# Projection units interleaved with the index-score matmuls: one more filler unit, and how the filler pieces are scheduled

A Trainium2 kernel in raw Bass, reviewed for correctness before it was run.

## The reference

~~~python
import math
import jax, jax.numpy as jnp
from jax import lax
import numpy as np
D_MODEL = 1024
BATCH = 1
SEQ = 1024
DEPTH = 1
DEC_BATCH = 1
DEC_SEQ = 32
PAST_LEN = 1024
CHUNK = 64
Q_BLOCK = 128
HEAD_DIM = 64
FOX_HEADS = 8
DSA_HEADS = 8
DSA_KV_HEADS = 2
IDX_HEADS = 4
IDX_DIM = 64
IDX_TOPK_MAX = 256
ROPE_THETA = 500000.0
ROT_DIM = HEAD_DIM // 4
FOX_WIDTH = FOX_HEADS * HEAD_DIM
DSA_WIDTH = DSA_HEADS * HEAD_DIM
DSA_KV_WIDTH = DSA_KV_HEADS * HEAD_DIM
MIX_WIDTH = FOX_WIDTH + DSA_WIDTH
D_FF = -(-8 * D_MODEL // (3 * 256)) * 256
ALPHA = (2 * DEPTH) ** 0.25
BETA = (8 * DEPTH) ** -0.25
LN_EPS = 1e-5
FORGET_BIAS_INIT = 3.0
IN_SIZES = (FOX_WIDTH, FOX_WIDTH, FOX_WIDTH, FOX_HEADS,
            DSA_WIDTH, DSA_KV_WIDTH, DSA_KV_WIDTH, IDX_HEADS * IDX_DIM, IDX_DIM, IDX_HEADS)
IN_WIDTH = sum(IN_SIZES)
IN_VALUE_PARTS = (2, 6)
kernel_name = "fox_dsa_hybrid_stream_step"
def layer_norm(x, g, b):
    xf = x.astype(jnp.float32)
    mu = jnp.mean(xf, -1, keepdims=True)
    var = jnp.mean(jnp.square(xf - mu), -1, keepdims=True)
    return ((xf - mu) * lax.rsqrt(var + LN_EPS) * g + b).astype(x.dtype)
def rope_tables(positions):
    half = ROT_DIM // 2
    inv_freq = ROPE_THETA ** (-jnp.arange(half, dtype=jnp.float32) * 2.0 / ROT_DIM)
    ang = positions.astype(jnp.float32)[:, None] * inv_freq[None, :]
    return jnp.cos(ang), jnp.sin(ang)
def partial_rope(x, cos, sin):
    half = ROT_DIM // 2
    x1, x2 = x[..., :half], x[..., half:ROT_DIM]
    cos = cos.astype(x.dtype)
    sin = sin.astype(x.dtype)
    return jnp.concatenate([x1 * cos - x2 * sin, x2 * cos + x1 * sin, x[..., ROT_DIM:]], axis=-1)
def project_inputs(x, positions, w_in, b_forget):
    B, S, _ = x.shape
    points, acc = [], 0
    for size in IN_SIZES[:-1]:
        acc += size
        points.append(acc)
    fq, fk, fv, ff, dq, dk, dv, iq, ik, iw = jnp.split(x @ w_in, points, axis=-1)
    cos, sin = rope_tables(positions)
    c4, s4 = cos[None, :, None, :], sin[None, :, None, :]
    fox_q = fq.reshape(B, S, FOX_HEADS, HEAD_DIM)
    fox_k = fk.reshape(B, S, FOX_HEADS, HEAD_DIM)
    fox_v = fv.reshape(B, S, FOX_HEADS, HEAD_DIM)
    fox_logf = jax.nn.log_sigmoid((ff + b_forget).astype(jnp.float32))
    dsa_q = partial_rope(dq.reshape(B, S, DSA_HEADS, HEAD_DIM), c4, s4)
    dsa_k = partial_rope(dk.reshape(B, S, DSA_KV_HEADS, HEAD_DIM), c4, s4)
    dsa_v = dv.reshape(B, S, DSA_KV_HEADS, HEAD_DIM)
    idx_q = partial_rope(iq.reshape(B, S, IDX_HEADS, IDX_DIM), c4, s4)
    idx_k = partial_rope(ik, cos[None], sin[None])
    return fox_q, fox_k, fox_v, fox_logf, dsa_q, dsa_k, dsa_v, idx_q, idx_k, iw
def fox_prompt(q, k, v, logf):
    B, S, H, Dh = q.shape
    ct = jnp.cumsum(logf, axis=1).transpose(0, 2, 1)
    kpos = jnp.arange(S)
    scale = Dh ** -0.5
    def block(i):
        start = i * Q_BLOCK
        qb = lax.dynamic_slice_in_dim(q, start, Q_BLOCK, axis=1)
        cq = lax.dynamic_slice_in_dim(ct, start, Q_BLOCK, axis=2)
        s = jnp.einsum('bqhd,bshd->bhqs', qb, k).astype(jnp.float32) * scale
        s = s + cq[..., None] - ct[:, :, None, :]
        qpos = start + jnp.arange(Q_BLOCK)
        s = jnp.where(kpos[None, :] <= qpos[:, None], s, -jnp.inf)
        p = jax.nn.softmax(s, axis=-1).astype(v.dtype)
        return jnp.einsum('bhqs,bshd->bqhd', p, v)
    out = lax.map(block, jnp.arange(S // Q_BLOCK))
    return jnp.moveaxis(out, 0, 1).reshape(B, S, H * Dh)
def fox_sample(q, k_new, v_new, lf_new, k_past, v_past, lf_past):
    B, T, H, Dh = q.shape
    P = k_past.shape[1]
    k = jnp.concatenate([k_past, k_new], axis=1)
    v = jnp.concatenate([v_past, v_new], axis=1)
    lp = lf_past.astype(jnp.float32)
    d_past = lax.cumsum(lp, axis=1, reverse=True) - lp
    c_new = jnp.cumsum(lf_new.astype(jnp.float32), axis=1)
    key_bias = jnp.concatenate([d_past, -c_new], axis=1)
    s = jnp.einsum('bqhd,bshd->bhqs', q, k).astype(jnp.float32) * Dh ** -0.5
    s = s + c_new.transpose(0, 2, 1)[..., None] + key_bias.transpose(0, 2, 1)[:, :, None, :]
    kpos = jnp.arange(P + T)
    qpos = P + jnp.arange(T)
    s = jnp.where(kpos[None, :] <= qpos[:, None], s, -jnp.inf)
    p = jax.nn.softmax(s, axis=-1).astype(v.dtype)
    return jnp.einsum('bhqs,bshd->bqhd', p, v).reshape(B, T, H * Dh)
def gathered_attention(q, k, v, idx, valid):
    B, Q, H, Dh = q.shape
    KVH = k.shape[2]
    gather = jax.vmap(lambda t, i: t[i])
    ks = gather(k, idx)
    vs = gather(v, idx)
    qg = q.reshape(B, Q, KVH, H // KVH, Dh)
    s = jnp.einsum('bqhgd,bqnhd->bqhgn', qg, ks).astype(jnp.float32) * Dh ** -0.5
    s = jnp.where(valid[:, :, None, None, :], s, -jnp.inf)
    p = jax.nn.softmax(s, axis=-1).astype(v.dtype)
    return jnp.einsum('bqhgn,bqnhd->bqhgd', p, vs).reshape(B, Q, H * Dh)
def dsa_select_attend(q, iq, iw, q_pos, k, v, ik, k_pos, top_k):
    logits = jnp.einsum('bqhd,bsd->bqhs', iq, ik)
    score = jnp.einsum('bqh,bqhs->bqs', iw, jax.nn.relu(logits)).astype(jnp.float32)
    q_chunk = q_pos // CHUNK
    adm = (k_pos[None, :] // CHUNK) <= q_chunk[:, None]
    score = jnp.where(adm[None], score, -jnp.inf)
    _, idx = lax.top_k(score, top_k)
    valid = (k_pos[idx] // CHUNK) <= q_chunk[None, :, None]
    return gathered_attention(q, k, v, idx, valid)
def dsa_prompt(q, iq, iw, k, v, ik, top_k):
    B, S = q.shape[:2]
    kpos = jnp.arange(S)
    def block(i):
        start = i * Q_BLOCK
        sl = lambda t: lax.dynamic_slice_in_dim(t, start, Q_BLOCK, axis=1)
        return dsa_select_attend(sl(q), sl(iq), sl(iw), start + jnp.arange(Q_BLOCK), k, v, ik, kpos, top_k)
    out = lax.map(block, jnp.arange(S // Q_BLOCK))
    return jnp.moveaxis(out, 0, 1).reshape(B, S, -1)
def post_sublayers(x, mix, ln1_g, ln1_b, w_gate, w_up, w_down, ln2_g, ln2_b):
    h = layer_norm(ALPHA * x + mix, ln1_g, ln1_b)
    f = (jax.nn.silu(h @ w_gate) * (h @ w_up)) @ w_down
    return layer_norm(ALPHA * h + f, ln2_g, ln2_b)
def setup_inputs(seed: int = 0) -> dict:
    key = jax.random.key(seed)
    ks = jax.random.split(key, 20)
    f32 = jnp.float32
    n = lambda k, s: jax.random.normal(k, s, f32)
    x_prompt = n(ks[0], (BATCH, SEQ, D_MODEL))
    x_sample = n(ks[1], (DEC_BATCH, DEC_SEQ, D_MODEL))
    cache_fox_k = n(ks[2], (DEPTH, DEC_BATCH, PAST_LEN, FOX_HEADS, HEAD_DIM))
    cache_fox_v = n(ks[3], (DEPTH, DEC_BATCH, PAST_LEN, FOX_HEADS, HEAD_DIM)) * BETA
    cache_fox_logf = jax.nn.log_sigmoid(FORGET_BIAS_INIT + n(ks[4], (DEPTH, DEC_BATCH, PAST_LEN, FOX_HEADS)))
    cache_dsa_k = n(ks[5], (DEPTH, DEC_BATCH, PAST_LEN, DSA_KV_HEADS, HEAD_DIM))
    cache_dsa_v = n(ks[6], (DEPTH, DEC_BATCH, PAST_LEN, DSA_KV_HEADS, HEAD_DIM)) * BETA
    cache_idx_k = n(ks[7], (DEPTH, DEC_BATCH, PAST_LEN, IDX_DIM))
    col_scale = jnp.concatenate([jnp.full((sz,), BETA if i in IN_VALUE_PARTS else 1.0, f32)
                                 for i, sz in enumerate(IN_SIZES)])
    w_in = n(ks[8], (DEPTH, D_MODEL, IN_WIDTH)) * D_MODEL ** -0.5 * col_scale
    b_forget = FORGET_BIAS_INIT + 0.5 * n(ks[9], (DEPTH, FOX_HEADS))
    w_out = n(ks[10], (DEPTH, MIX_WIDTH, D_MODEL)) * MIX_WIDTH ** -0.5 * BETA
    ln1_g = 1.0 + 0.05 * n(ks[11], (DEPTH, D_MODEL))
    ln1_b = 0.02 * n(ks[12], (DEPTH, D_MODEL))
    w_gate = n(ks[13], (DEPTH, D_MODEL, D_FF)) * D_MODEL ** -0.5
    w_up = n(ks[14], (DEPTH, D_MODEL, D_FF)) * D_MODEL ** -0.5 * BETA
    w_down = n(ks[15], (DEPTH, D_FF, D_MODEL)) * D_FF ** -0.5 * BETA
    ln2_g = 1.0 + 0.05 * n(ks[16], (DEPTH, D_MODEL))
    ln2_b = 0.02 * n(ks[17], (DEPTH, D_MODEL))
    return {"x_prompt": x_prompt, "x_sample": x_sample,
            "cache_fox_k": cache_fox_k, "cache_fox_v": cache_fox_v, "cache_fox_logf": cache_fox_logf,
            "cache_dsa_k": cache_dsa_k, "cache_dsa_v": cache_dsa_v, "cache_idx_k": cache_idx_k,
            "w_in": w_in, "b_forget": b_forget, "w_out": w_out, "ln1_g": ln1_g, "ln1_b": ln1_b,
            "w_gate": w_gate, "w_up": w_up, "w_down": w_down, "ln2_g": ln2_g, "ln2_b": ln2_b}
def reference(x_prompt, x_sample, cache_fox_k, cache_fox_v, cache_fox_logf, cache_dsa_k, cache_dsa_v,
              cache_idx_k, w_in, b_forget, w_out, ln1_g, ln1_b, w_gate, w_up, w_down, ln2_g, ln2_b):
    S = x_prompt.shape[1]
    T = x_sample.shape[1]
    P = cache_fox_k.shape[2]
    topk_prompt = min(IDX_TOPK_MAX, S // 4)
    topk_sample = min(IDX_TOPK_MAX, (P + T) // 4)
    pos_p = jnp.arange(S)
    pos_s = P + jnp.arange(T)
    kpos_s = jnp.arange(P + T)
    yp, ys = x_prompt, x_sample
    p_st = [[] for _ in range(6)]
    s_st = [[] for _ in range(6)]
    for l in range(DEPTH):
        fq, fk, fv, flf, dq, dk, dv, iq, ik, iw = project_inputs(yp, pos_p, w_in[l], b_forget[l])
        fox_o = fox_prompt(fq, fk, fv, flf)
        dsa_o = dsa_prompt(dq, iq, iw, dk, dv, ik, topk_prompt)
        mix = jnp.concatenate([fox_o, dsa_o], axis=-1) @ w_out[l]
        yp = post_sublayers(yp, mix, ln1_g[l], ln1_b[l], w_gate[l], w_up[l], w_down[l], ln2_g[l], ln2_b[l])
        for lst, arr in zip(p_st, (fk, fv, flf, dk, dv, ik)):
            lst.append(arr)
        gq, gk, gv, glf, eq, ek, ev, jq, jk, jw = project_inputs(ys, pos_s, w_in[l], b_forget[l])
        fox_s = fox_sample(gq, gk, gv, glf, cache_fox_k[l], cache_fox_v[l], cache_fox_logf[l])
        k_all = jnp.concatenate([cache_dsa_k[l], ek], axis=1)
        v_all = jnp.concatenate([cache_dsa_v[l], ev], axis=1)
        ik_all = jnp.concatenate([cache_idx_k[l], jk], axis=1)
        dsa_s = dsa_select_attend(eq, jq, jw, pos_s, k_all, v_all, ik_all, kpos_s, topk_sample)
        mix_s = jnp.concatenate([fox_s, dsa_s], axis=-1) @ w_out[l]
        ys = post_sublayers(ys, mix_s, ln1_g[l], ln1_b[l], w_gate[l], w_up[l], w_down[l], ln2_g[l], ln2_b[l])
        for lst, arr in zip(s_st, (gk, gv, glf, ek, ev, jk)):
            lst.append(arr)
    p_fox_k, p_fox_v, p_fox_logf, p_dsa_k, p_dsa_v, p_idx_k = [jnp.stack(a, axis=0) for a in p_st]
    s_fox_k, s_fox_v, s_fox_logf, s_dsa_k, s_dsa_v, s_idx_k = [jnp.stack(a, axis=0) for a in s_st]
    return (yp, ys, p_fox_k, p_fox_v, p_fox_logf, p_dsa_k, p_dsa_v, p_idx_k,
            s_fox_k, s_fox_v, s_fox_logf, s_dsa_k, s_dsa_v, s_idx_k)
_drawn_inputs = setup_inputs
def setup_inputs(seed=0):
    import zlib
    import numpy as np
    out = dict(_drawn_inputs(seed))
    spreads = {}
    factors = {'cache_fox_k': 2.694,
     'cache_fox_logf': 8.0,
     'cache_dsa_k': 3.407,
     'cache_idx_k': 3.069,
     'ln1_b': 2.841,
     'ln2_b': 2.88}
    for name, (base, spread) in spreads.items():
        noise = np.random.default_rng([zlib.crc32(name.encode()), seed]).standard_normal(out[name].shape)
        drawn = base * np.exp(spread * noise) if base else spread * noise
        out[name] = __import__('jax').numpy.asarray(drawn.astype(out[name].dtype))
    for name, factor in factors.items():
        out[name] = (out[name] * factor).astype(out[name].dtype)
    return out
~~~

## The kernel before

This version passed the check below.

Parts that the change does not touch are left out, as marked.

~~~python
import concourse.bass as bass
from concourse import mybir
F32 = mybir.dt.float32
F32R = mybir.dt.float32r
BF16 = mybir.dt.bfloat16
FP16 = mybir.dt.float16
I32 = mybir.dt.int32
I8 = mybir.dt.int8
I16 = mybir.dt.int16
U16 = mybir.dt.uint16
ALU = mybir.AluOpType
ACT = mybir.ActivationFunctionType
P = 128
D = 1024
KD = D // P
SEQ, NEW, PAST = 1024, 32, 1024
ROWS = SEQ + NEW
NT = SEQ // P
TILES = [(t, t * P, P) for t in range(NT)] + [(NT, SEQ, NEW)]
KEYS_S = PAST + NEW
HD = 64
FOX_H, DSA_H, KV_H, IDX_H = 8, 8, 2, 4
ROT = HD // 4
HALF = ROT // 2
CHUNK = 64
TOPK = 256
D_FF = -(-8 * D // (3 * 256)) * 256
ALPHA = 2.0 ** 0.25
LN_EPS = 1e-5
SCALE = HD ** -0.5
BIG = 1e30
LOWEST = -3e38
C_FQ, C_FK, C_FV = 0, 512, 1024
C_FF = 1536
C_DQ = C_FF + FOX_H
C_DK = C_DQ + DSA_H * HD
C_DV = C_DK + KV_H * HD
C_IQ = C_DV + KV_H * HD
C_IK = C_IQ + IDX_H * HD
C_IW = C_IK + HD
IN_WIDTH = C_IW + IDX_H
TC = ROWS // 3
NCH = 3
SEG = []
# ... lines 45 to 49 left out
SCORES = _at + KEYS_S
NSEG = len(SEG)
ON_DVE = [(3, 2), (4, 0)]
ON_ACT = [(6,), (5, 1)]
COL = {j: i for i, j in enumerate(j for part in range(2) for j in ON_DVE[part] + ON_ACT[part])}
SETS = [slice(0, 3), slice(3, NSEG)]
ACT_COLS = [slice(2, 3), slice(5, 7)]
N_ACT = sum(len(x) for x in ON_ACT)
BITS = 16
# ... lines 59 to 71 left out
def build(nc, d):
# ... lines 73 to 100 left out
    c["scale_rows"] = nc.dram_tensor("scale_rows", (2 * NT * KV_H, BH * P), F32, kind="Internal").ap()
    c["loaded"] = [nc.alloc_semaphore(f"loaded{i}") for i in range(NT + 1)]
    c["loaded_at"] = [0] * (NT + 1)
    d["down_a"] = nc.dram_tensor("down_a", (7, NB, P, 4 * P), F32, kind="Internal").ap()
    d["down_w"] = nc.dram_tensor("down_w", (4, NB, P, 4 * P), F32, kind="Internal").ap()
    d["kept"] = nc.dram_tensor("kept_rows", (4, P, D), F32, kind="Internal").ap()
    for name in ("stacked_even", "stacked_odd", "kb_loaded0", "c_done", "bias_stored", "lf_loaded"):
        c[name] = nc.alloc_semaphore("fox_" + name)
    project(nc, d, c)
    c["loaded_at"] = [x + 48 * (k < KD) for k, x in enumerate(c["loaded_at"])]
    for name in ("dsa_k_loaded", "wo_hi_done", "wo_lo_done", "mT_hi_done", "mT_lo_done"):
        c[name] = nc.alloc_semaphore(name)
    fox(nc, d, c)
    dsa(nc, d, c)
    c["loaded_at"] = [x + (48, 48, 48, 32, 32, 16, 16, 16, 16)[i] for i, x in enumerate(c["loaded_at"])]
    mix_and_ffn(nc, d, c)
IX = (IDX_H + 1) * HD
GROUPS = [("ix", [(C_IQ, IX + IDX_H), (C_FF, FOX_H)], False),
          ("dq", [(C_DQ, 256)], False), ("fv", [(C_FV, 256)], False),
          ("dq", [(C_DQ + 256, 256)], False), ("fv", [(C_FV + 256, 256)], False),
          ("dkv", [(C_DK, 256)], False),
          ("fk", [(C_FK, 256)], True), ("fk", [(C_FK + 256, 256)], True),
          ("fq", [(C_FQ, 256)], True), ("fq", [(C_FQ + 256, 256)], True)]
NG = len(GROUPS)
FK = [g[0] for g in GROUPS].index("fk")
FILLS = 5
IX_GAP = 3
TOGETHER = 4
X_PARTS = [slice(0, TOGETHER * P), slice(TOGETHER * P, ROWS)]
def width(g):
    return sum(n for _, n in GROUPS[g][1])
UNITS = []
for _g, (_name, _, _tr) in enumerate(GROUPS):
    if _tr:
        UNITS += [(_g, _m, _c) for _m in range(2) for _c in range(NCH)]
    else:
        UNITS += [(_g, _t, None) for _t in range(NT + 1)]
OF_GROUP = [[u for u, x in enumerate(UNITS) if x[0] == g] for g in range(NG)]
ROPED = [u for u, x in enumerate(UNITS) if GROUPS[x[0]][0] in ("ix", "dq", "dkv")]
STAGED = [u for u, x in enumerate(UNITS) if GROUPS[x[0]][0] != "ix"]
TRANS = [u for u, x in enumerate(UNITS) if GROUPS[x[0]][2]]
NSTAGE = 4
def stack_even(sp, c, c_, to):
    lower, upper, cols = slice(0, HD), slice(HD, P), slice(0, SEQ)
    q, k_hi, k_lo = to
    sp.dma_start(f32(q[lower, cols]), f32(c["qT_hi"][lower, c_, cols])).then_inc(c["stacked_even"], 16)
    sp.dma_start(f32(q[upper, cols]), f32(c["qT_lo"][lower, c_, cols])).then_inc(c["stacked_even"], 16)
    for part in (lower, upper):
        sp.dma_start(f32(k_hi[part, cols]), f32(c["kT_hi"][lower, c_, cols])).then_inc(c["stacked_even"], 16)
        sp.dma_start(f32(k_lo[part, cols]), f32(c["kT_lo"][lower, c_, cols])).then_inc(c["stacked_even"], 16)
def stack_odd(sp, c, c_):
    lower, upper, cols = slice(0, HD), slice(HD, P), slice(0, SEQ)
    for to, of in (("qT_hi", "qT_lo"), ("kT_hi", "kT_hi"), ("kT_lo", "kT_lo")):
        sp.dma_start(f32(c[to][lower, c_, cols]), f32(c[of][upper, c_, cols])).then_inc(c["stacked_odd"], 16)
def project(nc, d, c):
    from contextlib import ExitStack
    with ExitStack() as ctx:
        def sem(name):
            return ctx.enter_context(nc.semaphore(name))
        tr, rest, end = c["t_region"], c["rest"], c["end"]
        pl = Places(nc, rest, end)
        x_hi = pl("x_hi", [P, KD, ROWS], F32R)
        x_lo = pl("x_lo", [P, KD, ROWS], F32R)
        first = Places(nc, pl.at, pl.at + 4 * KD * 256)
        w_hi = [pl(f"w_hi{s}", [P, KD, 256], F32R) for s in range(2)]
        second = Places(nc, pl.at, pl.at + 4 * KD * 256)
        w_lo = [pl(f"w_lo{s}", [P, KD, 256], F32R) for s in range(2)]
        third = Places(nc, pl.at, pl.at + 4 * KD * 256)
        w_raw = pl("w_raw", [P, KD, 256], F32)
        c["stack0"] = [first("stack0_q", [P, SEQ], F32R), first("stack0_k_hi", [P, SEQ], F32R),
                       second("stack0_k_lo", [P, SEQ], F32R)]
        ones = Places(nc, second.at, second.end)("ones", [FOX_H, SEQ], F32)
        c["key_bias0"] = second("key_bias0", [P, SEQ], F32)
        negc = third("negc", [FOX_H, SEQ], F32)
        lf_past = c["lf_past"] = third("lf_past", [FOX_H, PAST], F32)
        half = tr + (rest - tr) // 2
        a = Places(nc, tr, half)
        x_raw = a("x_raw", [P, KD, ROWS], F32)
        a = Places(nc, tr, half)
        ix_row = a("ix_row", [P, NT + 1, IX + HD], F32)
        relu = [a(f"relu{s}", [P, KEYS_S], F32) for s in range(2)]
        past_ik = a("past_ik", [P, PAST], F32)
        b = Places(nc, half, rest)
        iT_hi = b("iT_hi", [P, 3, ROWS], F32R)
        iT_lo = b("iT_lo", [P, 3, ROWS], F32R)
        iT_new = b("iT_new", [P, 3, NEW], F32)
        above_buf = Places(nc, half, rest)("above_top", [P, KEYS_S], F32)
        b = Places(nc, half, rest)
        w0_raw = b("w0_raw", [P, KD, width(0)], F32)
        w0_hi = b("w0_hi", [P, KD, width(0)], F32R)
        w0_lo = b("w0_lo", [P, KD, width(0)], F32R)
        stage = [pl(f"stage{s}", [P, TC], F32) for s in range(NSTAGE)]
        iwff = pl("iwff", [P, NT + 1, IDX_H + FOX_H], F32)
        zf = pl("zf", [P, NT + 1, FOX_H], F32)
        az = pl("az", [P, NT + 1, FOX_H], F32)
        lz = pl("lz", [P, NT + 1, FOX_H], F32)
        bf = pl("b_forget_rows", [P, FOX_H], F32)
        cos = pl("cos", [P, NT + 1, HALF], F32)
        sin = pl("sin", [P, NT + 1, HALF], F32)
        ra = pl("rope_a", [P, IDX_H + 1, HALF], F32)
        rb = pl("rope_b", [P, IDX_H + 1, HALF], F32)
        rc = pl("rope_c", [P, IDX_H + 1, HALF], F32)
        rd = pl("rope_d", [P, IDX_H + 1, HALF], F32)
        key_buf = pl("key_buf", [P, KEYS_S], I32)
        cnt = pl("cnt", [P, NSEG], F32)
        want = pl("want", [P, NSEG], F32)
        reached = pl("reached", [P, NSEG], F32)
        candidate = pl("candidate", [P, NSEG], F32)
        low = pl("low", [P, NSEG], F32)
        sides = pl("sides", [P, NSEG], F32)
        most = pl("most", [P, NSEG], F32)
        konst = pl("konst", [P, NSEG], F32)
        top_value = pl("top_value", [P, NSEG], F32)
        top_key = pl("top_key", [P, NSEG], F32)
        bias_new = pl("bias_new", [FOX_H, NEW], F32)
        score, ident = c["score"], c["ident"]
        pj = ctx.enter_context(nc.psum_tensor("pj", [P, 2, 512], F32))
        pi = ctx.enter_context(nc.psum_tensor("pi", [P, 6 * 512], F32))
        allowed, lowered, offset = (pi[:, c0:c0 + NSEG] for c0 in (1024, 1032, 1040))
        x_loaded, loaded_at = c["loaded"], c["loaded_at"]
        x_hi_done, x_lo_done = sem("x_hi_done"), sem("x_lo_done")
        w0_loaded, w_loaded, w_hi_done, w_lo_done = sem("w0_loaded"), sem("w_loaded"), sem("w_hi_done"), sem("w_lo_done")
        unit_done, unit_out = sem("unit_done"), sem("unit_out")
        roped = sem("roped")
        t_lo_done = sem("t_lo_done")
        stage_free = [sem(f"stage_free{s}") for s in range(NSTAGE)]
        small_loaded, past_loaded = sem("small_loaded"), sem("past_loaded")
        consts, rope_step = sem("consts"), sem("rope_step")
        i_tr, i_hi, i_lo, i_new = sem("i_tr"), sem("i_hi"), sem("i_lo"), sem("i_new")
        i_qk, i_relu, i_sum = sem("i_qk"), sem("i_relu"), sem("i_sum")
        z_done, l_done, logf_done = sem("z_done"), sem("l_done"), sem("logf_done")
        step = sem("step")
        key_done, planes_done = sem("key_done"), sem("planes_done")
        aim = [sem("aim_x"), sem("aim_y")]
        act_counted, top_set, above_done = sem("act_counted"), sem("top_set"), sem("above_done")
        rest_done, low_set, side_done = sem("rest_done"), sem("low_set"), sem("side_done")
        bank_step = sem("rows_out")
        ranked, lfT_done = sem("ranked"), sem("lfT_done")
        c_done, bias_stored = c["c_done"], c["bias_stored"]
        block = ctx.enter_context(nc.Block())
        x_rows = d["xT"].rearrange("(k p) n -> k p n", p=P)
        w_cols = d["w_in"].rearrange("(k p) n -> p k n", p=P)
        def weights(g):
            return (w0_raw, w0_hi, w0_lo) if g == 0 else (w_raw, w_hi[g % 2], w_lo[g % 2])
        def hi_plane(j):
            _, at, rows, L = SEG[j]
            return score[0:rows, at:at + L].bitcast(I16)[:, 0:L]
        def lo_plane(j):
            _, at, rows, L = SEG[j]
            return score[0:rows, at:at + L].bitcast(U16)[:, L:2 * L]
        def key(j):
            _, at, rows, L = SEG[j]
            return score[0:rows, at:at + L]
        def above(j):
            buf = key_buf[:, :].bitcast(F32) if MASKED.index(j) % 2 else above_buf[:, :]
            return buf[0:SEG[j][2], 0:SEG[j][3]]
        def side(j):
            _, at, rows, L = SEG[j]
            return score[0:rows, at:at + L].bitcast(BF16)[:, 0:L]
        def flags(i, j):
            at = i * KEYS_S
            return key_buf[0:SEG[j][2], :].bitcast(BF16)[:, at:at + SEG[j][3]]
        def ranks(j):
            if j % 2 and j > 1 or j == NSEG - 1:
                return w_raw[0:SEG[j][2], :, :].rearrange("p k n -> p (k n)")[:, 0:SEG[j][3]]
            at = 512 if j == 1 else 0
            return pi[0:SEG[j][2], at:at + SEG[j][3]]
        def junk(j):
            rows, L = SEG[j][2:]
            if j == NSEG - 1:
                return key_buf[0:rows, :].bitcast(I8)[:, 3072:3072 + L]
            return pi[0:rows, 0:L]
        def marks(i, j):
            at = i * 896
            return key_buf[0:SEG[j][2], :].bitcast(BF16)[:, at:at + SEG[j][3]]
        def bank_number(u):
            if u < AFTER[0]:
                return u if u < 2 * TOGETHER else u % 2
            return (0, 2, 3, 4, 1)[(u - AFTER[0]) % 5]
        def bank(u, rows, n):
            b = bank_number(u)
            at = 512 * ((b + 1) % 6)
            return pj[0:rows, b, 0:n] if b < 2 else pi[0:rows, at:at + n]
        def before_in_bank(u):
            return max((v for v in range(u) if bank_number(v) == bank_number(u)), default=None)
        def loads_of(g):
            return 16 * sum(len(GROUPS[i][1]) for i in range(1, g + 1))
        def stage_value(i):
            return sum({"dkv": 32, "fq": 0}.get(GROUPS[UNITS[STAGED[j]][0]][0], 16)
                       for j in range(i % NSTAGE, i + 1, NSTAGE))
        def aims(p, r):
            return p * (BITS + 1) + r + 1
        def counts_by(p, r, part):
            return (p * BITS + r) * N_ACT + (len(ON_ACT[0]) if part == 0 else N_ACT)
        MASKED = ON_ACT[0] + ON_ACT[1] + ON_DVE[0] + ON_DVE[1]
        def ready_in_slot(u):
            k = u - AFTER[0]
            rows = sum(not GROUPS[UNITS[v][0]][2] for v in AFTER)
            return (4 * min(k, rows) + 5 * max(0, k - rows) + 4) // 3
        def chunks(j):
            L = SEG[j][3]
            if j == NSEG - 1:
                return [(0, 512), (512, PAST), (PAST, KEYS_S)]
            n = -(-L // 512)
            return [(i * L // n, (i + 1) * L // n) for i in range(n)]
        IDX = [(j, k, pair) for j in range(NSEG) for k in chunks(j) for pair in range(IDX_H // 2)]
        def index_bank(n, half):
            return pi[:, 1024 * (n % 3) + 512 * half:1024 * (n % 3) + 512 * half + 512]
        last = OF_GROUP[1][IX_GAP]
        BEFORE, BETWEEN = range(last), last
        FILLERS = range(last + 1, last + 1 + FILLS)
        def summed(n):
            j, (k0, k1), pair = IDX[n]
            return 2 * (k1 - k0) + 256 + (2 * SEG[j][3] if k1 == SEG[j][3] and pair == 1 else 0)
        TOTAL = sum(summed(n) for n in range(len(IDX)))
        UP_TO = [0] + [FILLS * KD * sum(summed(m) for m in range(n + 1)) // TOTAL for n in range(len(IDX))]
        def pieces(n):
            return [(FILLERS[x // KD], x % KD) for x in range(UP_TO[n], UP_TO[n + 1])]
        AFTER = range(FILLERS[-1] + 1, len(UNITS))
        @block.sync
        def _(sp):
            def load_w(g):
                if g >= 2:
                    sp.wait_ge(w_hi_done, g)
                    sp.wait_ge(w_lo_done, g)
                at = 0
                for c0, n in GROUPS[g][1]:
                    sp.dma_start(weights(g)[0][:, :, at:at + n], w_cols[:, :, c0:c0 + n])\
                        .then_inc(w_loaded, 16)
                    at += n
            (c0, n0), (c1, n1) = GROUPS[0][1]
            sp.dma_start(w0_raw[:, :, n0:n0 + n1], w_cols[:, :, c1:c1 + n1]).then_inc(w0_loaded, 16)
            for k in range(KD):
                sp.dma_start(w0_raw[:, k, 0:n0], w_cols[:, k, c0:c0 + n0]).then_inc(x_loaded[k], 16)
                sp.dma_start(x_raw[:, k, X_PARTS[0]], x_rows[k][:, X_PARTS[0]]).then_inc(x_loaded[k], 16)
            for k in range(KD):
                sp.wait_ge(x_hi_done, k + 1)
                sp.dma_start(x_raw[:, k, X_PARTS[1]], x_rows[k][:, X_PARTS[1]]).then_inc(x_loaded[k], 16)
            sp.dma_start(cos[:, :, :], d["cos"]).then_inc(small_loaded, 16)
            sp.dma_start(sin[:, :, :], d["sin"]).then_inc(small_loaded, 16)
            sp.dma_start(bf[:, :], d["b_forget"].partition_broadcast(P)).then_inc(small_loaded, 16)
            load_w(1)
            sp.wait_ge(x_lo_done, 2 * KD)
            for r in range(2):
                sp.dma_start(past_ik[r * HD:(r + 1) * HD, :], d["past_ikT"]).then_inc(past_loaded, 16)
            n_out = 0
            for g in range(NG):
                name = GROUPS[g][0]
                if g < 2:
                    load_w(g + 2)
                for u in OF_GROUP[g]:
                    _, t, ch = UNITS[u]
                    if u == OF_GROUP[g][3] and 2 <= g < NG - 2:
                        load_w(g + 2)
                    if GROUPS[g][2]:
                        s = STAGED.index(u) % NSTAGE
                        if name == "fk":
                            sp.wait_ge(unit_out, u + 1)
                            f0 = (g - FK) * 256 + t * P
                            sp.dma_start(d["fkT"][f0:f0 + P, ch * TC:(ch + 1) * TC],
                                         stage[s][:, :]).then_inc(stage_free[s], 16)
                        continue
                    _, r0, rows = TILES[t]
                    if u in ROPED:
                        sp.wait_ge(roped, ROPED.index(u) + 1)
                    else:
                        sp.wait_ge(unit_out, u + 1)
                    if name == "ix":
                        sp.dma_start(d["ik"][r0:r0 + rows, :], ix_row[0:rows, t, IX - HD:IX]).then_inc(bank_step, 16)
                        n_out += 16
                    if u not in STAGED:
                        continue
                    i = STAGED.index(u)
                    s = stage[i % NSTAGE]
                    if name == "dkv":
                        sp.dma_start(d["dk"][r0:r0 + rows, :], s[0:rows, 0:P]).then_inc(stage_free[i % NSTAGE], 16)
                        sp.dma_start(d["dv"][r0:r0 + rows, :], s[0:rows, P:2 * P]).then_inc(stage_free[i % NSTAGE], 16)
                    else:
                        c0 = GROUPS[g][1][0][0] - (C_DQ if name == "dq" else C_FV)
                        sp.dma_start(d[name][r0:r0 + rows, c0:c0 + 256], s[0:rows, 0:256])\
                            .then_inc(stage_free[i % NSTAGE], 16)
                if g == NG - 2:
                    sp.wait_ge(t_lo_done, TRANS.index(OF_GROUP[g][-1]) + 1)
                    stack_even(sp, c, 0, c["stack0"])
                if g == 2:
                    sp.wait_ge(logf_done, 1)
                    sp.dma_start(d["logf"][0:SEQ, :].rearrange("(t p) h -> p t h", p=P),
                                 c["logf"][:, 0:NT, :]).then_inc(bank_step, 16)
                    sp.dma_start(d["logf"][SEQ:ROWS, :], c["logf"][0:NEW, NT, :]).then_inc(bank_step, 16)
                    n_out += 32
            sp.wait_ge(c["stacked_even"], 96)
            stack_odd(sp, c, 0)
            sp.wait_ge(ranked, 2)
            sp.dma_start(lf_past[:, :], d["past_logfT"]).then_inc(c["lf_loaded"], 16)
            sp.wait_ge(c_done, 1)
            sp.dma_start(d["negc"], negc[:, :]).then_inc(bias_stored, 16)
            sp.wait_ge(c_done, 2)
            sp.dma_start(d["bias_s"][:, PAST:KEYS_S], bias_new[:, :]).then_inc(bias_stored, 16)
            sp.wait_ge(bias_stored, 32)
            sp.dma_start(c["key_bias0"][:, :], d["negc"][0].partition_broadcast(P)).then_inc(c["kb_loaded0"], 16)
            sp.wait_ge(bank_step, n_out)
            for s in range(NSTAGE):
                last = max(i for i in range(len(STAGED)) if i % NSTAGE == s)
                sp.wait_ge(stage_free[s], stage_value(last))
        @block.scalar
        def _(act):
            def split_w(g):
                n = width(g)
                act.wait_ge(w_loaded, loads_of(g))
                if g >= 3:
                    act.wait_ge(unit_done, OF_GROUP[g - 2][-1] + 1)
                raw, hi, _ = weights(g)
                nc.scalar.copy(hi[:, :, 0:n], raw[:, :, 0:n]).then_inc(w_hi_done, 1)
            def copy_out(u):
                g, t, ch = UNITS[u]
                name = GROUPS[g][0]
                act.wait_ge(unit_done, u + 1)
                if u in STAGED:
                    i = STAGED.index(u)
                    if i >= NSTAGE:
                        act.wait_ge(stage_free[i % NSTAGE], stage_value(i - NSTAGE))
                        if STAGED[i - NSTAGE] in TRANS:
                            act.wait_ge(t_lo_done, TRANS.index(STAGED[i - NSTAGE]) + 1)
                if GROUPS[g][2]:
                    if u == TRANS[0]:
                        act.wait_ge(i_sum, 2 * len(IDX))
                    hi = c["kT_hi"] if name == "fk" else c["qT_hi"]
                    m = 2 * ((g - FK) % 2) + t
                    sc = 1.0 if name == "fk" else SCALE
                    nc.scalar.activation(stage[i % NSTAGE][:, :], bank(u, P, TC), ACT.Copy, scale=sc)
                    nc.scalar.activation(hi[:, m, ch * TC:(ch + 1) * TC], bank(u, P, TC), ACT.Copy,
                                         scale=sc).then_inc(unit_out, 1)
                    return
                rows = TILES[t][2]
                if name == "ix":
                    if t == 0:
                        act.wait_ge(consts, 5)
                    nc.scalar.copy(iwff[0:rows, t, :], bank(u, rows, IX + IDX_H + FOX_H)[:, IX:])
                    dst, n = ix_row[0:rows, t, 0:IX], IX
                else:
                    dst, n = stage[i % NSTAGE][0:rows, 0:256], 256
                nc.scalar.copy(dst, bank(u, rows, n)).then_inc(unit_out, 1)
            def index_hi():
                for t, r0, rows in TILES:
                    act.wait_ge(i_tr, t + 1)
                    src = pi[:, (t % 6) * 512:(t % 6) * 512 + 3 * P].rearrange("p (a r) -> p a r", a=3)
                    nc.scalar.copy(iT_hi[:, :, r0:r0 + rows], src[:, :, 0:rows]).then_inc(i_hi, 1)
            def planes(j):
                rows, L = SEG[j][2:]
                act.wait_ge(key_done, j + 1)
                halves = key_buf[0:rows, 0:L]
                nc.scalar.copy(hi_plane(j), halves.bitcast(I16)[:, 1:2 * L:2])
                nc.scalar.copy(lo_plane(j), halves.bitcast(U16)[:, 0:2 * L:2]).then_inc(planes_done, 1)
            def index_relu():
                act.wait_ge(z_done, 1)
                nc.scalar.activation(az[:, :, :], az[:, :, :], ACT.Exp, scale=-1.0).then_inc(l_done, 1)
                act.wait_ge(l_done, 1)
                nc.scalar.activation(lz[:, :, :], az[:, :, :], ACT.Ln, bias=1.0).then_inc(l_done, 1)
                for n, (j, (k0, k1), pair) in enumerate(IDX):
                    rows, w = SEG[j][2], k1 - k0
                    act.wait_ge(i_qk, n + 1)
                    if n >= 2:
                        act.wait_ge(i_sum, 2 * (n - 1))
                    both = pi[0:rows, 1024 * (n % 3):1024 * (n % 3) + 1024].rearrange("p (h n) -> p h n", h=2)
                    nc.scalar.activation(relu[n % 2][0:rows, 0:2 * w].rearrange("p (h n) -> p h n", h=2), both[:, :, 0:w],
                                         ACT.Relu).then_inc(i_relu, 1)
                    for u, k in pieces(n):
                        if k == KD - 1:
                            take(u)
                    if k0 == 0 and pair == 1 and j >= 1:
                        planes(j - 1)
                planes(NSEG - 1)
            act.wait_ge(step, 1)
            nc.scalar.copy(most[:, 0:1], want[:, 0:1])
            act.wait_ge(w0_loaded, 16)
            for k in range(KD):
                act.wait_ge(x_loaded[k], loaded_at[k] + 32)
                last = nc.scalar.copy(w0_hi[:, k, :], w0_raw[:, k, :])
                if k == KD - 1:
                    last.then_inc(w_hi_done, 1)
                nc.scalar.copy(x_hi[:, k, X_PARTS[0]], x_raw[:, k, X_PARTS[0]]).then_inc(x_hi_done, 1)
            for k in range(KD):
                act.wait_ge(x_loaded[k], loaded_at[k] + 48)
                nc.scalar.copy(x_hi[:, k, X_PARTS[1]], x_raw[:, k, X_PARTS[1]]).then_inc(x_hi_done, 1)
            split_w(1)
            act.wait_ge(x_lo_done, 2 * KD)
            def take(u):
                g = UNITS[u][0]
                if u == OF_GROUP[g][0] and 1 <= g < NG - 1:
                    split_w(g + 1)
                copy_out(u)
            for u in BEFORE:
                take(u)
            index_hi()
            take(BETWEEN)
            index_relu()
            left, counts = list(AFTER), [0]
            def evacuate(k):
                while left and ready_in_slot(left[0]) <= k:
                    take(left.pop(0))
            def count(plane, j, bias, into):
                i = counts[0]
                if i >= 1:
                    act.wait_ge(act_counted, i)
                rows, col = SEG[j][2], slice(COL[j], COL[j] + 1)
                nc.scalar.activation(junk(j), plane(j), ACT.Sign, scale=-1.0, bias=bias[0:rows, col],
                                     accum_out=into[0:rows, col]).then_inc(act_counted, 1)
                counts[0] += 1
            act.wait_ge(i_relu, len(IDX))
            act.wait_ge(planes_done, NSEG)
            for p, plane in enumerate((hi_plane, key)):
                for r in range(BITS):
                    for part in range(2):
                        act.wait_ge(aim[part], aims(p, r))
                        for j in ON_ACT[part]:
                            if p == 1 and r == 0:
                                act.wait_ge(rest_done, 6 if j == NSEG - 1 else MASKED.index(j) + 1)
                            count(plane, j, candidate, cnt)
# ... lines 519 to 612 left out
        def _(pe):
            def unit(u, ks=range(KD)):
# ... lines 615 to 617 left out
                if ks[0] == 0:
# ... lines 619 to 622 left out
                    if bank_number(u) >= 2 and u >= AFTER[0]:
                        pe.wait_ge(i_relu, len(IDX))
                for k in ks:
                    if u in (0, TOGETHER):
# ... lines 627 to 652 left out
            def index_scores():
# ... lines 654 to 656 left out
                halves = [slice(HD * r, HD * r + HD) for r in range(2)]
                for n, (j, (k0, k1), q) in enumerate(IDX):
                    t, w = SEG[j][0], k1 - k0
                    if n >= 3:
# ... lines 661 to 695 left out
        def _(dve):
# ... lines 697 to 740 left out
            nc.vector.scalar_tensor_tensor(c["logf"][:, :, :], zf[:, :, :], 0.0, lz[:, :, :], ALU.min,
                                           ALU.subtract).then_inc(logf_done, 1)
            for i, (j, (k0, k1), pair) in enumerate(IDX):
                t, at, rows, L = SEG[j]
                w = k1 - k0
# ... lines 746 to 882 left out
BH = 4
LAG = 3
TR_BANKS = 3
SPLITS = 4
# ... lines 887 to 969 left out
FOX_AHEAD = [(1, 2, 0), (2, 1, 0), (1, 0, 1), (2, 0, 2), (1, 3, 2), (2, 3, 3), (1, 1, 4), (2, 2, 5)]
# ... lines 971 to 986 left out
DSA_AHEAD = [
# ... lines 988 to 1001 left out
def attention(nc, ctx, pl, exps, scales, c, tag, batches, parts_of_steps, ahead, source, loads, pe_first, act_first, dve_first, logits, bias,
              sample_values, sample_cols, places, out_sample, sp_beside=None, act_beside=None, pool_beside=None,
              dve_beside=None, pe_between=None, act_between=None, dve_between=None, spread=False, idle=(0, 0, 0)):
    def sem(name):
        return ctx.enter_context(nc.semaphore(f"{tag}_{name}"))
    ident = c["ident"]
    steps, slots, before, items = plan(batches, parts_of_steps, ahead)
    spread = before[1::2] if spread else []
    if spread:
        for n, it in enumerate(before):
            it.after = before[n - 2:n - 1] if n >= 2 else []
# ... lines 1013 to 1023 left out
    ps = ctx.enter_context(nc.psum_tensor(f"{tag}_logits", [P, 3 * 512], F32))
    pt = ctx.enter_context(nc.psum_tensor(f"{tag}_transposed", [P, TR_BANKS, 512], F32))
    po = ctx.enter_context(nc.psum_tensor(f"{tag}_outputs", [P, 2, 512], F32))
# ... lines 1027 to 1038 left out
    def logits_at(it):
        at = 1024 if it.small else 0
        area = pt[:, 0:2, :].rearrange("p b n -> p (b n)") if it in spread else ps
        return area[:, at:at + it.keys]
    def sums(batch):
# ... lines 1044 to 1283 left out
def fox(nc, d, c):
    from contextlib import ExitStack
    with ExitStack() as ctx:
        def sem(name):
            return ctx.enter_context(nc.semaphore(name))
# ... lines 1289 to 1325 left out
        S = c
# ... lines 1327 to 1474 left out
        attention(nc, ctx, pl, [exp_a, exp_b, exp_c], scales, c, "fox", batches, filled(batches), fox_ahead(batches), source, loads, lambda pe: None,
                  lambda act: None, dve_first, logits, bias, sample_values, 4 * HD, places, out_sample, pe_between=pe_between, spread=True, idle=(2, 8, 5))
MIX_ORDER = [1, 5, 2, 6, 3, 7, 0, 4, NT]
W_RAW = 5
W_LOADS = {-2: (0, 1, 2), -1: (3, 4), 0: (5, 6, 7)}
M_FIRST = 0
Q_ORDER = [7, 3, 6, 2, 5, NT, 1, 4, 0]
Q_GROUPS = [(1, 2), (3, 4, 5), (6, 7), (8,)]
W_ACT = {-1: (0, 1, 2), 3: (3, 4), 4: (5, 6), 6: (7,)}
W_DVE = {(-1, 0): (0,), (0, 0): (1,), (0, 1): (2,), (3, 1): (3, 4), (4, 1): (5, 6), (6, 1): (7,)}
# ... lines 1485 to 1494 left out
def dsa(nc, d, c):
    from contextlib import ExitStack
    with ExitStack() as ctx:
        def sem(name):
            return ctx.enter_context(nc.semaphore(name))
# ... lines 1500 to 1529 left out
        S = c
# ... lines 1531 to 1811 left out
SAMPLE_AT = 4
# ... lines 1813 to 1961 left out
NB = D_FF // (2 * P)
NF = D_FF // P
PART = ROWS // 2
PIECE = PART // 2
KH = KD // 2
SLOTS = 9
RAWS = 4
LATE = 8
SAMPLES_FROM = 4
S_OUT = 2 * NB + 3
S_SCALE = S_OUT + 5
TILE_ORDER = [1, 2, 3, 0]
SCHEME = [("A11", "B11", "X"), ("S2", "T2", "Y"), ("A12", "B21", "X"), ("S1", "T1", "Z"), ("S3", "T3", "Y"),
          ("A22", "T4", "V"), ("S4", "B22", "Z")]
NQ = len(SCHEME)
Q_OF = {a: q for q, (a, _, _) in enumerate(SCHEME)}
DOWN = [("A11", "B11", 0), ("A12", "B21", 0), ("S2", "T2", 4), ("S1", "T1", 0), ("S4", "B22", 0), ("S3", "T3", 4), ("A22", "T4", 0)]
A_AT = {"A11": 0, "A12": 1, "A22": 2, "S1": 3, "S2": 4, "S3": 5, "S4": 6}
W_AT = {"T1": 0, "T3": 1, "T4": 2, "T2": 3}
OPENS = [True, False, True, True, False, False, True]
TILE_BY_TILE = [4, 0, 0, 3, 0, 0, LATE]
ADDED = [[(0, 1), (4, 0), (4, 1)], [(0, 0)], [(0, 1)], [(4, 1)], [(0, 1)], [(4, 0), (4, 1)], [(4, 0)]]
STEPS = 7 * NB
# ... lines 1985 to 1996 left out
S_HIGHS = {"first": ["B12", "B22 kept", "B11", "B21"], "T1": ["T1"], "T2": ["T2"], "rest": ["T3", "T4", "B22"]}
EARLY = [("S", "first"), ("B11", 0), ("B11", 1), ("B11", 2), ("B21", 0)]
PAIRED = [(x, j) for x, j0 in (("T3", 0), ("B22", 0), ("T3", 2), ("B22", 2), ("T4", 0), ("T4", 2)) for j in (j0, j0 + 1)]
TRANSPOSED = EARLY + [("B21", 1), ("B21", 2), ("T1", 0), ("T1", 1), ("T1", 2), ("T2", 0), ("B11", 3), ("T1", 3), ("T2", 1),
                      ("B21", 3), ("T2", 2), ("T2", 3)] + PAIRED
COPIED = EARLY + [("B21", 1), ("B21", 2), ("T1", 0), ("T1", 1), ("T1", 2), ("T2", 0), ("S", "T1"), ("B11", 3), ("T1", 3),
                  ("S", "T2"), ("T2", 1), ("B21", 3), ("T2", 2), ("T2", 3), ("S", "rest")] + PAIRED
LOWERED = EARLY + [("T1", 0), ("T1", 1), ("B21", 1), ("B11", 3), ("T1", 2), ("S", "T1"), ("T2", 0), ("B21", 2), ("T1", 3), ("B21", 3),
                   ("S", "T2"), ("T2", 1), ("T2", 2), ("T2", 3)] + PAIRED[:6] + [("S", "rest")] + PAIRED[6:]
BANKS = {("B11", 0): 2, ("B11", 1): 3, ("B11", 2): 4, ("B21", 0): 5, ("B21", 1): 3, ("B21", 2): 4, ("T1", 0): 2, ("T1", 1): 5,
         ("T1", 2): 6, ("T2", 0): 7, ("B11", 3): 0, ("T1", 3): 2, ("T2", 1): 6, ("B21", 3): 3, ("T2", 2): 7, ("T2", 3): 6}
BANKS.update({(x, j): 7 - j % 2 for x in ("T3", "B22", "T4") for j in range(4)})
ROWS_MADE = [("T1", 0), ("T1", 1), ("T1", 2), ("T2", 0), ("T2", 1), ("T1", 3), ("T2", 2), ("T2", 3)] + [
# ... lines 2010 to 2026 left out
def mix_and_ffn(nc, d, c):
    from contextlib import ExitStack
    with ExitStack() as ctx:
        def sem(name):
            return ctx.enter_context(nc.semaphore(name))
        pp = ctx.enter_context(nc.psum_tensor("ffn", [P, 8, 512], F32))
# ... lines 2033 to 2110 left out
        NM = 2 * NB
        NP = NM * NQ
# ... lines 2113 to 2138 left out
        LN_ROUND = [list(range(0, 4)), list(range(4, 8))]
# ... lines 2140 to 2826 left out
_OUTS = {"y": (ROWS, D), "fkT": (FOX_H * HD, ROWS), "fv": (ROWS, FOX_H * HD), "logf": (ROWS, FOX_H),
         "dk": (ROWS, KV_H * HD), "dv": (ROWS, KV_H * HD), "ik": (ROWS, HD)}
_SCRATCH = {"dq": (ROWS, DSA_H * HD), "negc": (FOX_H, SEQ), "bias_s": (FOX_H, KEYS_S)}
def kernel(**inputs):
# ... lines 2831 to 2850 left out
    d = {k: nc.dram_tensor("in_" + k, v.shape, mybir.dt.from_np(v.dtype), kind="ExternalInput").ap()
         for k, v in arrays.items()}
    for k, shape in _OUTS.items():
        d[k] = nc.dram_tensor("out_" + k, shape, F32, kind="ExternalOutput").ap()
    for k, shape in _SCRATCH.items():
        d[k] = nc.dram_tensor("scratch_" + k, shape, F32, kind="Internal").ap()
# ... lines 2857 to 2867 left out
~~~

## The change

While the tensor engine computes the sparse-attention index scores, it fills its gaps with pieces of the input projection. The change moves one more projection unit, the first row tile of the first `fv` group, out of the later `AFTER` phase and into that window. The five earlier fillers keep their proportional spread. All eight contraction steps of the new unit are issued together at the second-last index step, where the tensor engine would otherwise wait for the scalar and vector engines.

~~~diff
--- before.py
+++ after.py
@@ -307,16 +307,17 @@
         def index_bank(n, half):
             return pi[:, 1024 * (n % 3) + 512 * half:1024 * (n % 3) + 512 * half + 512]
         last = OF_GROUP[1][IX_GAP]
         BEFORE, BETWEEN = range(last), last
-        FILLERS = range(last + 1, last + 1 + FILLS)
+        FILLERS = range(last + 1, last + 2 + FILLS)
         def summed(n):
             j, (k0, k1), pair = IDX[n]
             return 2 * (k1 - k0) + 256 + (2 * SEG[j][3] if k1 == SEG[j][3] and pair == 1 else 0)
         TOTAL = sum(summed(n) for n in range(len(IDX)))
         UP_TO = [0] + [FILLS * KD * sum(summed(m) for m in range(n + 1)) // TOTAL for n in range(len(IDX))]
         def pieces(n):
-            return [(FILLERS[x // KD], x % KD) for x in range(UP_TO[n], UP_TO[n + 1])]
+            spread = [(FILLERS[x // KD], x % KD) for x in range(UP_TO[n], UP_TO[n + 1])]
+            return spread + [(FILLERS[-1], k) for k in range(KD) if n == len(IDX) - 2]
         AFTER = range(FILLERS[-1] + 1, len(UNITS))
         @block.sync
         def _(sp):
             def load_w(g):
~~~

## The check

The check is the build for the chip, then a run in the instruction-level simulator with its race detector on. The run must end, and the outputs must be finite and agree with the reference within bounds. The ways it can end:

A. it passes
B. a data race: two accesses to the same memory (SBUF, PSUM or DRAM) that nothing orders, a PSUM bank conflict among them
C. a semaphore race: a wait that different increments can meet, or an increment or clear that is not ordered with a wait and can change what the wait sees
D. deadlock or hang: instructions wait on each other for ever, whether the build finds the cycle, the simulator stops, or the run times out
E. NaN or inf turns up in an output or on the way
F. wrong values: finite, but they differ from the reference by more than the check allows
G. a read of memory that was never written or still holds another tile's data, or an access out of bounds
H. the build refuses the kernel: no space, an operand or instruction that the hardware rules do not allow, or a check of the builder such as low-precision accumulation
I. the chip stops the program with an error

## The review, before the run

**Unit numbers.** Group 0 (`ix`) is units 0–8, group 1 (`dq`) is 9–17 and group 2 (`fv`) starts at 18. `last = OF_GROUP[1][IX_GAP]` is 12, so `FILLERS` was 13–17, exactly the rest of group 1. It is now 13–18, and `AFTER` starts at 19. Unit 18 is the first filler from another group, so it also triggers that group's weight handling.

**Issue order.** The segment table is not shown. The indices suggest seven segments with L = 384, 512, 640, 768, 896, 1024 and 1056. That gives 13 chunks and 26 entries in `IDX`.
- `TOTAL` is 21120 + 6656 + 10560 = 38336.
- `summed(25)` is 64 + 256 + 2112 = 2432 and `summed(24)` is 320.
- `UP_TO[24]` and `UP_TO[25]` are both 37, and `UP_TO[26]` is 40.

So `pieces(24)` is all of unit 18, while `pieces(25)` is unit 17 with k = 5, 6, 7. Unit 18 finishes before unit 17. The exact lengths do not matter, because the last step carries the 2·L term and always keeps some pieces of unit 17.

**`unit_done` (PE to ACT).** The waits assume that units finish in numerical order. After units 0–16 and 18 the value is 18, with unit 17 unfinished.

At n = 24 ACT reaches `take(18)`. Since `u == OF_GROUP[g][0]`, it calls `split_w(3)`. Its guard is `act.wait_ge(unit_done, OF_GROUP[g - 2][-1] + 1)`, which is 18, and unit 18's own increment meets it. ACT then writes `hi[:, :, 0:n]`. By `w_hi[g % 2]` this is `w_hi[1]`, the buffer group 1 uses.

PE still has to read `w_hi[1]` at k = 5, 6, 7 for unit 17. Nothing orders those reads against the ACT write. Before the change, value 18 meant that unit 17 was complete. Whether the low half, `w_lo[1]`, has the same exposure depends on code that is not shown.

**`unit_out` (ACT to DVE and SP).** **`unit_out` (from ACT).** ACT now copies unit 18 before unit 17. After unit 18's copy the count is 18, the value that stands for unit 17. A rope step for unit 17 that waits for 18 could read `stage[0]` before ACT fills it. This is a second hazard of the same kind.

**Deadlock.** `copy_out(18)` waits for `unit_done` 19, which needs unit 17 at PE step 25. Score bank 25 % 3 was last used at step 22, whose ReLU is already done, so PE can run ahead and ACT is released. Group 3's raw load is issued by SP at the start of group 1, before that group's stores, so `w_loaded` can reach 48. A path that drops group 3's low split for a unit outside `AFTER` would hang later, but the overwrite comes first.

**PSUM.** Unit 18 takes bank 18 % 2 = 0 while unit 17's open accumulation is in bank 1. The Trainium skill's PSUM page scopes the clear of the accumulate bits to a bank and its quadrants, so the two groups do not disturb each other. Unit 19 also maps to bank 0, and `before_in_bank(19)` finds 18.

**Staging.** Unit 18 uses `stage[1]`, guarded by `stage_value(5)`. Unit 17 uses `stage[0]`, guarded by `stage_value(4)`. Both are free by then.

**Semaphores.** As far as shown, `unit_done` is raised by PE alone and `unit_out` by ACT alone. The increments are in a fixed order, so the fault is unordered memory access, not an ambiguous count.

**Shapes and numerics.** Unit 18 is a 256-column row unit handled by the general `copy_out` branch. There is no new dtype or out-of-range index.

**Least trusted place.** The `w_hi[1]` overwrite in `split_w(3)` at step 24, against unit 17's last three contraction steps. Without a race detector it would corrupt `dq` for the sample rows.

Chances: A 3%, B 80%, C 2%, D 7%, E 1%, F 3%, G 1%, H 3%, I 0%.

Forecast: B

## The result

The version failed with a data race.

~~~text
RaceCondition: Single-core race (core 0)
WRITE(w_hi1_65) without proper synchronization with prior op READ(w_hi1_65) which is PE instruction #609, but this WRITE is only synchronized with PE instructions through #604.
Prior Instruction I-2238 :  PE Matmult out=[dt.float32@pj_set+512:[[1024, 32], [1, 256]]] in=[dt.float32r@w_hi1_65_set+1280:[[2048, 128], [1, 256]], dt.float32r@x_lo_63_set+6304:[[8448, 128], [1, 32]]] start_tensor_calc=False stop_tensor_calc=False tile_size=(128, 32) tile_position=(0, 0) 
Current Instruction I-563 : ACT TensorCopy wait:S[unit_done]>=18 out=[dt.float32r@w_hi1_65_set:[[2048, 128], [1, 2048]]] in=[dt.float32@w_raw_68_set:[[2048, 128], [1, 2048]]]  update:S[w_hi_done]++1
~~~

## The repair

A later version passed the same check. Against the failing version:

~~~diff
--- before.py
+++ after.py
@@ -307,22 +307,22 @@
         def index_bank(n, half):
             return pi[:, 1024 * (n % 3) + 512 * half:1024 * (n % 3) + 512 * half + 512]
         last = OF_GROUP[1][IX_GAP]
         BEFORE, BETWEEN = range(last), last
         FILLERS = range(last + 1, last + 2 + FILLS)
         def summed(n):
             j, (k0, k1), pair = IDX[n]
             return 2 * (k1 - k0) + 256 + (2 * SEG[j][3] if k1 == SEG[j][3] and pair == 1 else 0)
         TOTAL = sum(summed(n) for n in range(len(IDX)))
-        UP_TO = [0] + [FILLS * KD * sum(summed(m) for m in range(n + 1)) // TOTAL for n in range(len(IDX))]
+        UP_TO = [0] + [FILLS * KD * sum(summed(m) for m in range(n + 1)) // TOTAL for n in range(len(IDX) - 2)]
+        UP_TO += [(FILLS + 1) * KD - 2, (FILLS + 1) * KD]
         def pieces(n):
-            spread = [(FILLERS[x // KD], x % KD) for x in range(UP_TO[n], UP_TO[n + 1])]
-            return spread + [(FILLERS[-1], k) for k in range(KD) if n == len(IDX) - 2]
+            return [(FILLERS[x // KD], x % KD) for x in range(UP_TO[n], UP_TO[n + 1])]
         AFTER = range(FILLERS[-1] + 1, len(UNITS))
         @block.sync
         def _(sp):
             def load_w(g):
                 if g >= 2:
                     sp.wait_ge(w_hi_done, g)
                     sp.wait_ge(w_lo_done, g)
                 at = 0
                 for c0, n in GROUPS[g][1]:
~~~

## Why

**The fault.** These two lines of the change bring it about together, the second by setting the order:

- `FILLERS = range(last + 1, last + 2 + FILLS)` adds unit 18.
- `return spread + [(FILLERS[-1], k) for k in range(KD) if n == len(IDX) - 2]` issues all of unit 18 at the second-last index step. The proportional spread of units 13–17 still ends at the last step.

**The arithmetic.** With the seven segment lengths that the review inferred, `IDX` has 26 entries. `UP_TO[24]` and `UP_TO[25]` are both 37, and `UP_TO[26]` is 40. So `pieces(24)` is unit 18 with k = 0 to 7, and `pieces(25)` is unit 17 with k = 5, 6, 7. Unit 18 finishes before unit 17.

**How the message comes about.** `unit_done` is a plain count, and the waits on it that are printed take n to mean that units 0 to n−1 are finished.

1. After units 0–16 and unit 18, the count is 18.
2. At n = 24 ACT calls `take(18)`. Unit 18 is the first unit of group 2, so `split_w(3)` runs.
3. Its guard `act.wait_ge(unit_done, OF_GROUP[g - 2][-1] + 1)` is a wait for 18, meant to say that unit 17 is finished. Unit 18 meets it instead.
4. `nc.scalar.copy(hi[:, :, 0:n], raw[:, :, 0:n])` then writes `w_hi[1]`. Nothing makes that write wait for PE's last reads of the buffer for unit 17.

The tool names these operations. The ACT instruction carries `wait:S[unit_done]>=18`, writes `w_hi1_65_set` and updates `w_hi_done`, which is `split_w(3)`.

The PE read starts at element 1280 of `w_hi1`, which is 5 · 256, so k = 5. Its `x_lo` offset 6304 is 5 · 1056 + 1024, so k = 5 again, at row 1024: the 32 sample rows of tile 8. The output `pj_set+512` is bank 1, which is 17 % 2. This is unit 17 at k = 5, the first piece left over by `UP_TO[25]` = 37. The write is ordered only after PE instruction 604, and the read is 609.

**The repair.** Two edits act together:

- `range(len(IDX) - 2)` with `UP_TO += [(FILLS + 1) * KD - 2, (FILLS + 1) * KD]` makes the last three entries 37, 46 and 48.
- `pieces` returns only the slice of that single increasing sequence.

`pieces(24)` is now unit 17 with k = 5, 6, 7 followed by unit 18 with k = 0 to 5. `pieces(25)` is unit 18 with k = 6, 7. Units finish in numerical order again, so `unit_done` at 18 does mean that unit 17 is finished, and the old guard in `split_w` is sufficient.

This cures the cause: the finishing order that the guard relies on is restored, and no wait was altered to quiet the checker. `FILLERS` is untouched in the repair and unit 18 stays a filler, so moving it was not the fault; issuing it ahead of unit 17's last three contraction steps was.

**Not settled.** The run stopped at this pair. It does not show whether the low split would also have overwritten `w_lo[1]`. Nor does it show whether a rope step would have taken unit 18's `unit_out` for unit 17's. The line of the PE code that is instruction 604 is left out, though the wait value points to unit 18's final matmul. The segment lengths are inferred, but k = 5 in the message agrees with them.

## On a chip

Yes, it can do harm: the Trainium skill's architecture page says that engines run in parallel and synchronise only through semaphores, and the code leaves PE's last reads of `w_hi[1]` unordered with ACT's overwrite. If ACT gets there first, part of group 1's weights is replaced by group 3's and values in the first 256 `dq` columns of the sample rows come out wrong, and nothing in the code would report it. Which engine wins depends on timing that no run above shows.

## The review in hindsight

The forecast was right, and so was the pair of accesses. The deciding step was to list the pieces of the last two index steps and see that "Unit 18 finishes before unit 17". The review then asked what a count of 18 would mean to `split_w(3)`. The predicted buffer and wait value appear in the tool's message, and its offsets give the predicted unit and the first of the three predicted contraction steps, k = 5.

One sentence claims too much: "Without a race detector it would corrupt `dq` for the sample rows." The copy covers the whole of `w_hi[1]`, while PE needs only its last three contraction steps soon afterwards, so PE may read them in time. "Could corrupt" is what the code supports. The second hazard, on `unit_out`, was worded as a possibility, and the run neither confirms nor refutes it.

## What to carry to other kernels

A count below the total does not by itself say which items are finished: a wait for "item + 1" relies on that item being among the first item + 1 to finish. When a change reorders work on the producing engine, list the new finishing order and re-read every wait of the form "item + 1", above all those that permit a buffer to be overwritten. When extra work is added to a proportional spread, extend the one increasing sequence rather than appending beside it, and work out the last two steps with numbers.
